# A change to a kernel

A Trainium2 kernel in Tile for eight cores. Each change is traced through the code before it is run; then its result is given, and at the end why.

## The inputs

From the reference program:

~~~python
D_MODEL = 1024
BATCH = 1
SEQ = 512
DEPTH = 2
CHUNK = 64
N_A_LAYERS = DEPTH // 2
N_B_LAYERS = DEPTH - N_A_LAYERS
EPS = 1e-6
MA_HEADS = 8
MA_QK = 64
MA_V = D_MODEL // MA_HEADS
MA_CONV = 4
MA_QK_COLS = 2 * MA_HEADS * MA_QK
MA_PROJ = MA_QK_COLS + 2 * D_MODEL + 2 * MA_HEADS
SB_HEADS = 16
SB_DIM = D_MODEL // SB_HEADS
SB_BLOCK = 128
PEER_HEADS = 8
PEER_NKEYS = 128
PEER_EXPERTS = PEER_NKEYS * PEER_NKEYS
PEER_QDIM = 256
PEER_TOPK = 16
PEER_BLOCK = 128
kernel_name = 'hybrid_mlstm_stickbreaking_peer'
_drawn_inputs = setup_float32
def setup_float32(seed: int = 0) -> dict:
    key = jax.random.key(0)
    ks = jax.random.split(key, 24)
    f32 = jnp.float32
    d = D_MODEL
    def nrm(k, shape, scale):
        return jax.random.normal(k, shape, f32) * scale
    def gain(k, shape):
        return 1.0 + 0.02 * jax.random.normal(k, shape, f32)
    if_base = jnp.concatenate([jnp.zeros((MA_HEADS,), f32), jnp.linspace(3.0, 6.0, MA_HEADS, dtype=f32)])
    return {
        'x': nrm(ks[0], (BATCH, SEQ, d), 1.0),
        'c': nrm(ks[1], (BATCH, d), 1.0),
        'ada_w': nrm(ks[2], (DEPTH, d, 6 * d), 0.5 * d ** -0.5),
        'ada_b': nrm(ks[3], (DEPTH, 6 * d), 0.01),
        'norm_mix_g': gain(ks[4], (DEPTH, d)),
        'norm_ffn_g': gain(ks[5], (DEPTH, d)),
        'ma_w_in': nrm(ks[6], (N_A_LAYERS, d, MA_PROJ), d ** -0.5),
        'ma_conv_w': nrm(ks[7], (N_A_LAYERS, MA_CONV, MA_QK_COLS), MA_CONV ** -0.5),
        'ma_b_if': if_base + nrm(ks[8], (N_A_LAYERS, 2 * MA_HEADS), 0.1),
        'ma_hnorm_g': gain(ks[9], (N_A_LAYERS, MA_HEADS, MA_V)),
        'ma_w_out': nrm(ks[10], (N_A_LAYERS, d, d), d ** -0.5),
        'kv_ada_w': nrm(ks[11], (d, 2 * d), 0.5 * d ** -0.5),
        'kv_ada_b': nrm(ks[12], (2 * d,), 0.01),
        'kv_norm_g': gain(ks[13], (d,)),
        'kv_w': nrm(ks[14], (d, 2 * d), d ** -0.5),
        'k_norm_g': gain(ks[15], (SB_DIM,)),
        'sb_w_q': nrm(ks[16], (N_B_LAYERS, d, d), d ** -0.5),
        'sb_q_norm_g': gain(ks[17], (N_B_LAYERS, SB_DIM)),
        'sb_w_out': nrm(ks[18], (N_B_LAYERS, d, d), d ** -0.5),
        'peer_w_q': nrm(ks[19], (DEPTH, d, PEER_HEADS * PEER_QDIM), d ** -0.5),
        'peer_sub_keys': nrm(ks[20], (DEPTH, 2, PEER_NKEYS, PEER_QDIM // 2), (PEER_QDIM // 2) ** -0.5),
        'peer_u': nrm(ks[21], (DEPTH, PEER_EXPERTS, d), d ** -0.5),
        'peer_v': nrm(ks[22], (DEPTH, PEER_EXPERTS, d), PEER_HEADS ** -0.5),
    }
def setup_float32(seed=0):
    import zlib
    import numpy as np
    out = dict(_drawn_inputs(seed))
    spreads = {}
    factors = {'ada_b': 3.67,
     'norm_mix_g': 7.136,
     'norm_ffn_g': 4.581,
     'ma_hnorm_g': 8.0,
     'kv_ada_b': 8.0,
     'kv_norm_g': 8.0,
     'k_norm_g': 8.0,
     'sb_q_norm_g': 8.0}
    for name, (base, spread) in spreads.items():
        noise = np.random.default_rng([zlib.crc32(name.encode()), seed]).standard_normal(out[name].shape)
        drawn = base * np.exp(spread * noise) if base else spread * noise
        out[name] = __import__('jax').numpy.asarray(drawn.astype(out[name].dtype))
    for name, factor in factors.items():
        out[name] = (out[name] * factor).astype(out[name].dtype)
    return out
def setup_inputs():
    return {k: jnp.asarray(v).astype(jnp.bfloat16) for k, v in setup_float32(0).items()}
~~~

## The kernel

This version passes the check below. Parts that the changes do not touch are left out, as marked.

~~~python
from concourse import mybir, bass
from concourse.kernels.custom_comms.mesh import (
    tile_mesh_allgather_device,
    tile_mesh_alltoall_device,
    tile_mesh_reducescatter_device,
)
DEBUG = False
RG = [list(range(8))]
BF = mybir.dt.bfloat16
F16 = mybir.dt.float16
F32 = mybir.dt.float32
I32 = mybir.dt.int32
ALU = mybir.AluOpType
ACT = mybir.ActivationFunctionType
AX = mybir.AxisListType
EPS = 1e-6
LNEXP = "natural_log_exp_and_others"
GELU = "gelu_and_others"
E8 = ("core_a", "core_b", "hbm")
def input_shard_spec():
    return {
        "kv_ada_w": (None, E8),
        "kv_ada_b": (E8,),
        "ma_hnorm_g": (None, E8, None),
        "sb_w_q": (None, None, E8),
        "peer_u": (None, E8, None),
        "peer_v": (None, E8, None),
    }
def kernel(tc, ins, outs):
    nc = tc.nc
    pid = nc.partition_id()
    V, S, T, P = nc.vector, nc.scalar, nc.tensor, nc.gpsimd
    ld = nc.sync.dma_start
    def dbg(name, ap):
        if DEBUG:
            d = nc.dram_tensor("dbg_" + name, list(ap.shape), ap.dtype)
            nc.sync.dma_start(out=d[tuple(slice(None) for _ in ap.shape)], in_=ap)
    from contextlib import ExitStack
    DI = mybir.DependencyInfo
    NOSYNC = DI(mybir.DependencyClass.NoSync, mybir.DependencyReason.DATA)
    SYNC = DI(mybir.DependencyClass.Sync, mybir.DependencyReason.DATA)
    tabs = {"pre": None, "cur": []}
    def use_set(name):
        p = S.preload_act_table_set(name)
        for i in tabs["cur"]:
            tc.add_manual_dep(p.ins, i.ins.name, NOSYNC, reason="table set order")
        if tabs["pre"] is not None:
            tc.add_manual_dep(p.ins, tabs["pre"].ins.name, NOSYNC, reason="table set order")
        tabs["pre"], tabs["cur"] = p, []
    def tact(*a, **k):
        i = S.activation(*a, **k)
        tc.add_manual_dep(i.ins, tabs["pre"].ins.name, NOSYNC, reason="table set order")
        tabs["cur"].append(i)
        return i
    def behind(i, j):
        tc.add_manual_dep(i.ins, j.ins.name, NOSYNC, reason="issue order")
        return i
    last, nxt = {}, {}
    chain = []
    def bulk(out, in_):
        i = ld(out=out, in_=in_)
        depth = nxt.get("depth", 4)
        if nxt.get("gate"):
            tc.add_manual_dep(i.ins, nxt["gate"].pop().ins.name, SYNC, reason="prefetch after the exchange")
        if len(chain) < depth:
            tc.add_manual_dep(i.ins, last["gs"].ins.name, SYNC, reason="prefetch after the all-gather")
        else:
            tc.add_manual_dep(i.ins, chain[-depth].ins.name, SYNC, reason="prefetch depth")
        chain.append(i)
        return i
    with ExitStack() as top:
# ... lines 72 to 77 left out
        def bank(name, tag, dt=F32, shape=(128, 512)):
            return (ps4 if tag == "mm" else ps).tile(list(shape), dt, name=name, tag=tag)
        stc = const.tile([8, 128], BF, name="stc")
        ld(out=stc[:], in_=ins["c"][0].rearrange("(k p) -> k p", p=128))
        st = const.tile([128, 128], BF, name="st")
        V.memset(st[:], 0.0)
        part_a, part_b, part_1 = bass.ds(pid * 256, 256), bass.ds(pid * 512 + 2048, 512), bass.ds(pid * 768, 768)
        aw = big.tile([128, 8, 1024], BF, name="aw", tag="wq0")
# ... lines 86 to 90 left out
        idf = const.tile([128, 128], F32, name="idf")
        P.memset(idf[:], 0.0)
        P.affine_select(out=idf[:], in_=idf[:], compare_op=ALU.not_equal, fill=1.0, base=0, pattern=[[-1, 128]], channel_multiplier=1)
        idb = const.tile([128, 128], BF, name="idb")
        V.tensor_copy(out=idb[:], in_=idf[:])
        idh = const.tile([128, 128], F16, name="idh")
        V.tensor_copy(out=idh[:], in_=idf[:])
# ... lines 98 to 101 left out
        bif = const.tile([1, 16], BF, name="bif")
        ldp(out=bif[:], in_=ins["ma_b_if"][:, :])
        warm = const.tile([128, 512], BF, name="warm")
        V.memset(warm[:], 0.5)
        def warm_up(n, after=None):
            for _ in range(n):
                pw = bank("pw", "u")
                m = T.matmul(pw[:], lhsT=warm[:, 0:128], rhs=warm[:], start=True, stop=True)
                if after is not None:
                    behind(m, after)
        warm_up(4)
        pair = const.tile([128, 128], F32, name="pair")
        onesf = const.tile([128, 128], F32, name="onesf")
        V.memset(onesf[:], 1.0)
        one_row = onesf[0:1, :]
        one16 = const.tile([1, 512], F16, name="one16")
        V.memset(one16[:], 1.0)
        epsc = const.tile([128, 1], F32, name="epsc")
        V.memset(epsc[:], EPS)
        cols = const.tile([128, 128], F32, name="cols")
        cols2 = const.tile([128, 128], F32, name="cols2")
        adaG = [const.tile([128, 48], F32, name="adaG0"), const.tile([128, 48], F32, name="adaG1")]
        adaK = const.tile([128, 16], F32, name="adaK")
        cs2 = const.tile([128, 8, 2], F16, name="cs2")
        a1k = const.tile([128, 8], F32, name="a1k")
        adaG1 = const.tile([128, 8, 8], F32, name="adaGx")
        kTs = const.tile([128, 2, 2, 128], BF, name="kTs")
        wout = big.tile([128, 8, 1024], BF, name="wout", tag="wout")
        uT = big.tile([128, 8, 2048], BF, name="uT", tag="uT")
        w1 = big.tile([128, 8, 384], BF, name="w1")
        wq1, wkv = w1[:, :, 0:128], w1[:, :, 128:384]
        ws1 = w1[:].bitcast(F16)
        x_own = res.tile([128, 512], F32, name="x_own")
        def u_load(L, t, es):
            for e in es:
                bulk(out=t[:, e, :], in_=ins["peer_u"][L][e * 128 : (e + 1) * 128, :])
        def src(un, e):
            if not isinstance(un, list):
                return un[:, e]
            return un[2][:, e - 11] if e >= 11 else un[e // 8][:, e % 8]
        def u_transpose(un, uT, es, after=None, eng=lambda e: V if e % 2 else S, cafter=None, vafter=None, tags=("u", "u")):
# ... lines 143 to 157 left out
        def ada_cols(wt, nb, bias, name, after=None):
            pa = bank("pa" + name, "u", F32, (128, nb, 2))
            for b in range(nb):
                for k in range(8):
                    m = T.matmul(pa[:, b, :], lhsT=wt[:, k, b * 128 : (b + 1) * 128], rhs=cs2[:, k, :], start=k == 0, stop=k == 7)
                    if after is not None:
                        behind(m, after)
            o = const.tile([128, nb], F32, name="ada_o" + name)
            V.tensor_add(out=o[:], in0=pa[:, :, 0], in1=bias[:, 0:nb])
            last["ada"] = V.tensor_add(out=o[:], in0=o[:], in1=pa[:, :, 1])
            last["pa"] = m
            return o
        def rstd_of(pool, ssq, n, name):
            r = pool.tile(list(ssq.shape), F32, name=name)
            np_ = ssq.shape[0]
            tact(r[:], ssq, ACT.Ln, bias=epsc[0:np_, :], scale=1.0 / n)
            tact(r[:], r[:], ACT.Exp, scale=-0.5)
            return r
        def fill_behind(n, i):
            pw = bank("pw", "t")
            for _ in range(n):
                last["fill"] = behind(T.matmul(pw[:], lhsT=warm[:, 0:128], rhs=warm[:], start=True, stop=True), i)
        mixer_engines = {mybir.EngineType.PE, mybir.EngineType.Activation, mybir.EngineType.DVE}
        def filler(n, tag="t"):
            pw = bank("pw", tag)
            for _ in range(n):
                T.matmul(pw[:], lhsT=warm[:, 0:128], rhs=warm[:], start=True, stop=True)
        def own_norm_T(pool, name, fill=0, mid=None):
            junk = pool.tile([128, 512], F32, name="junk" + name, tag="X0")
            ssq = pool.tile([128, 1], F32, name="ssq" + name, tag="ssq")
# ... lines 188 to 196 left out
            xn = pool.tile([128, 512], F32, name="xn" + name, tag="X1")
            V.tensor_scalar(xn[:], x_own[:], r[:], None, ALU.mult)
            pts = [bank("pT" + name, "mm", F32, (128, 2, 2, 64)) for _ in range(2)]
            for k in range(4):
# ... lines 201 to 204 left out
        def out_proj_residual(pool, yA, w, g, name, after=None):
            py = bank("py" + name, "mm")
            for k in range(8):
                for n in range(2):
                    last["py"] = T.matmul(py[64 * n : 64 * n + 64, :], lhsT=yA[:, k, :], rhs=w[:, k, n * 512 : (n + 1) * 512], start=k == 0, stop=k == 7)
                    if after is not None:
                        behind(last["py"], after)
            tmp = pool.tile([128, 512], F32, name="tmp" + name, tag="X3")
            V.tensor_mul(out=tmp[:], in0=py[:], in1=g[:])
            V.tensor_add(out=x_own[:], in0=x_own[:], in1=tmp[:])
        def v_load(L):
            t = bv.tile([128, 16, 1024], BF, name="vv", tag="vv")
            vs = ins["peer_v"][L].rearrange("(i j) d -> j i d", j=128)
            for i in range(16):
                bulk(out=t[:, i : i + 1, :], in_=vs[:, i : i + 1, :])
            return t
        A = [adaG[0][:], adaG[1][:]]
        rows_d = [nc.dram_tensor("gate_rows%d" % L, [2, 1024], F32) for L in range(2)]
        def gate_rows(L, dep=None, ld=ld):
            g1 = res.tile([128, 512], F32, name="g1_%d" % L, tag="g1")
            g2 = res.tile([128, 1024], F32, name="g2_%d" % L, tag="g2")
            ws = [ld(out=rows_d[L][i].rearrange("(k p) -> p k", p=128), in_=A[L][:, c : c + 8]) for i, c in enumerate((16, 40))]
            if dep is not None:
                for w in ws:
                    tc.add_manual_dep(w.ins, dep.ins.name, SYNC, reason="after the exchange")
            for n in range(2):
                r = ld(out=g1[64 * n : 64 * n + 64, :], in_=rows_d[L][0:1, n * 512 : (n + 1) * 512].to_broadcast([64, 512]))
                tc.add_manual_dep(r.ins, ws[0].ins.name, SYNC, reason="row written")
            r = ld(out=g2[:], in_=rows_d[L][1:2, :].to_broadcast([128, 1024]))
            tc.add_manual_dep(r.ins, ws[1].ins.name, SYNC, reason="row written")
            nxt["g1"], nxt["g2"] = g1, g2
        with tc.sbuf_pool(name="m0", bufs=1) as m0:
            xnat = m0.tile([128, 4, 1024], BF, name="xnat")
# ... lines 238 to 240 left out
            w4 = m0.tile([128, 8, 384], BF, name="w4")
            wg16 = m0.tile([128, 8, 16], BF, name="wg16")
            hng = m0.tile([128, 128], BF, name="hng")
            xob = m0.tile([128, 512], BF, name="xob")
            kn = m0.tile([128, 2, 2, 128], BF, name="kn")
            un0 = bv.tile([128, 16, 1024], BF, name="un0", tag="vv")
            pcc = bank("pcc", "u", BF, (128, 8))
            i_pcc = T.transpose(pcc[:], stc[:], idb[0:8, 0:8])
            ccol = m0.tile([128, 8], F32, name="ccol")
            V.tensor_copy(out=ccol[:], in_=pcc[:])
            sc = m0.tile([128, 8], F32, name="sc")
            i_sc = tact(sc[:], ccol[:], ACT.Exp, scale=-1.0)
            V.tensor_scalar(sc[:], sc[:], 1.0, None, ALU.add)
            V.reciprocal(sc[:], sc[:])
            V.tensor_mul(out=sc[:], in0=sc[:], in1=ccol[:])
# ... lines 256 to 259 left out
            abc = m0.tile([128, 12], F32, name="abc")
# ... lines 261 to 265 left out
            def later(i):
                tc.add_manual_dep(i.ins, last["ada"].ins.name, SYNC, reason="issue order")
                return i
# ... lines 269 to 283 left out
            st2 = const.tile([128, 128], BF, name="st2")
# ... lines 285 to 288 left out
            for h in range(2):
                ldp(out=st2[80:81, 64 * h : 64 * h + 64], in_=ins["sb_q_norm_g"][:, :])
                ldp(out=st2[81:82, 64 * h : 64 * h + 64], in_=ins["k_norm_g"][:].unsqueeze(0))
            headones = const.tile([128, 128], BF, name="headones")
            later(V.memset(headones[:], 0.0))
            for h in range(2):
                later(V.memset(headones[64 * h : 64 * h + 64, 64 * h : 64 * h + 64], 1.0))
            negones = const.tile([128, 128], F16, name="negones")
            later(V.memset(negones[:], -1.0))
            negtri = const.tile([128, 128], F16, name="negtri")
            later(P.affine_select(out=negtri[:], in_=negones[:], compare_op=ALU.is_gt, fill=0.0, base=0, pattern=[[-1, 128]], channel_multiplier=1))
            drop = const.tile([128, 128], F16, name="drop")
            later(P.memset(drop[:], 0.0))
            later(P.affine_select(out=drop[:], in_=drop[:], compare_op=ALU.is_gt, fill=-30000.0, base=0, pattern=[[1, 128]], channel_multiplier=-1))
            strict01 = const.tile([128, 128], F16, name="strict01")
            later(V.memset(strict01[:], 1.0))
            later(P.affine_select(out=strict01[:], in_=strict01[:], compare_op=ALU.is_gt, fill=0.0, base=0, pattern=[[1, 128]], channel_multiplier=-1))
            utri = const.tile([128, 128], F32, name="utri")
            later(P.affine_select(out=utri[:], in_=onesf[:], compare_op=ALU.is_ge, fill=0.0, base=0, pattern=[[1, 128]], channel_multiplier=-1))
            iota_i = const.tile([128, 128], I32, name="iota_i")
            later(P.iota(iota_i[:], pattern=[[1, 128]], base=0, channel_multiplier=0))
            rank_i = const.tile([128, 112], I32, name="rank_i")
            later(P.iota(rank_i[:, 0:64], pattern=[[1, 64]], base=0, channel_multiplier=0))
            later(P.iota(rank_i[:, 64:112].rearrange("p (a b) -> p a b", b=4), pattern=[[16, 12], [1, 4]], base=64, channel_multiplier=0))
            iota8 = const.tile([128, 128, 8], F16, name="iota8")
            later(P.tensor_copy(out=iota8[:], in_=iota_i[:].unsqueeze(2).to_broadcast([128, 128, 8])))
            nhalf = const.tile([128, 1], F32, name="nhalf")
            later(P.memset(nhalf[:], -0.5))
            pc = bank("pc", "t", BF, (128, 128))
            last["pa"] = behind(T.transpose(pc[:], st[:], idb[:]), last["pa"])
            behind(V.tensor_copy(out=cols[:], in_=pc[:]), last["ada"])
            xT = m0.tile([128, 8, 512], BF, name="xT")
            ssq = m0.tile([128, 4], F32, name="ssq0")
            for a in range(4):
                pt = bank("px", "mm", BF, (128, 8, 128))
                for k in range(8):
                    last["px"] = behind(T.transpose(pt[:, k, :], xnat[:, a, k * 128 : (k + 1) * 128], idb[:]), last["pa"])
                jk = m0.tile([128, 1024], BF, name="jk", tag="jk%d" % (a % 2))
                if a % 2:
                    behind(S.copy(out=xT[:, :, a * 128 : (a + 1) * 128], in_=pt[:]), i_sc)
                    behind(V.scalar_tensor_tensor(jk[:], xnat[:, a, :], 1.0, xnat[:, a, :], ALU.mult, ALU.mult, accum_out=ssq[:, a : a + 1]), last["ada"])
                else:
                    behind(V.tensor_copy(out=xT[:, :, a * 128 : (a + 1) * 128], in_=pt[:]), last["ada"])
                    behind(S.activation(jk[:], xnat[:, a, :], ACT.Square, accum_out=ssq[:, a : a + 1]), i_sc)
            rs0 = m0.tile([128, 4], F32, name="rs0")
            lnm = m0.tile([128, 4], F32, name="lnm")
            tact(lnm[:], ssq[:], ACT.Ln, bias=epsc[:], scale=1.0 / 1024.0)
            tact(rs0[:], lnm[:], ACT.Exp, scale=-0.5)
            wgf = m0.tile([128, 8, 2], F32, name="wgf")
            later(V.tensor_copy(out=wgf[:, :, 0:1], in_=wg16[:, :, bass.ds(pid, 1)]))
            later(V.tensor_copy(out=wgf[:, :, 1:2], in_=wg16[:, :, bass.ds(pid + 8, 1)]))
            gb = m0.tile([1, 2], F32, name="gbias")
            later(V.tensor_copy(out=gb[:, 0:1], in_=bif[:, bass.ds(pid, 1)]))
            later(V.tensor_copy(out=gb[:, 1:2], in_=bif[:, bass.ds(pid + 8, 1)]))
            lnc = m0.tile([128, 1], F32, name="lnc")
            V.memset(lnc[:], -2.772588722239781)
            qkp = m0.tile([128, 515], F32, name="qkp")
            v1 = m0.tile([128, 4, 129], F16, name="v1")
            V.memset(v1[:, :, 128:129], 1.0)
            zrow = m0.tile([128, 512], F32, name="zrow", tag="ce")
            later(P.memset(zrow[:], 0.0))
            cmask = m0.tile([128, 128], F32, name="cmask")
            later(P.memset(cmask[:], 0.0))
            later(P.affine_select(out=cmask[:], in_=cmask[:], compare_op=ALU.is_ge, fill=1e30, base=0, pattern=[[1, 128]], channel_multiplier=-1))
            m0_sched = tc.manual_schedule(engines=mixer_engines)
            m0_sched.__enter__()
            filler(4)
            gs = m0.tile([128, 8], F32, name="gs")
            last["gs"] = V.scalar_tensor_tensor(gs[:], A0[:, 8:16], 1.0, cols[:, 16:24], ALU.add, ALU.mult)
            u_load(0, un0, range(8))
            wo0 = ins["ma_w_out"][0].rearrange("(k p) e -> p k e", p=128)
            for k in range(8):
                bulk(out=wout[:, k : k + 1, :], in_=wo0[:, k : k + 1, :])
            wgx = m0.tile([128, 8, 2], F32, name="wgx")
            V.tensor_mul(out=wgx[:], in0=wgf[:], in1=gs[:].unsqueeze(2).to_broadcast([128, 8, 2]))
            wsum = m0.tile([128, 1], F32, name="wsum")
            wg4 = m0.tile([128, 8, 4], F16, name="wg4")
            V.tensor_copy(out=wg4[:, :, 0:2], in_=wgx[:])
            V.tensor_sub(out=wg4[:, :, 2:4], in0=wgx[:], in1=wg4[:, :, 0:2])
            sh16 = m0.tile([128, 8], F16, name="sh16")
            V.tensor_copy(out=sh16[:], in_=A0[:, 0:8])
            w4s = m0.tile([128, 8, 384], F16, name="w4s")
            def scale(k, c0, c1, eng):
                if eng is S:
                    S.activation(w4s[:, k, c0:c1], w4[:, k, c0:c1], ACT.Copy, scale=gs[:, k : k + 1])
                else:
                    V.tensor_scalar(w4s[:, k, c0:c1], w4[:, k, c0:c1], gs[:, k : k + 1], None, ALU.mult)
            pgb = bank("pgb", "u", F32, (1, 2))
            for k in range(8):
                T.matmul(pgb[:], lhsT=A0[:, k : k + 1], rhs=wgf[:, k, :], start=k == 0, stop=k == 7)
            pR = bank("pR", "u")
            for a in range(4):
                T.matmul(pR[:, a * 128 : (a + 1) * 128], lhsT=rs0[:, a : a + 1].to_broadcast([128, 128]), rhs=idf[:], start=True, stop=True)
            Rb = m0.tile([128, 512], F32, name="Rb")
            S.copy(out=Rb[:], in_=pR[:])
            pg = bank("pg", "t", F32, (128, 4, 4))
            for a in range(4):
                for k in range(8):
                    T.matmul(pg[:, a, :], lhsT=xT[:, k, a * 128 : (a + 1) * 128], rhs=wg4[:, k, :], start=k == 0, stop=k == 7)
            gbr = m0.tile([1, 2], F32, name="gbr")
            V.tensor_add(out=gbr[:], in0=gb[:], in1=pgb[:])
            pgB = bank("pgB", "u", F32, (128, 2))
            T.matmul(pgB[:], lhsT=one_row, rhs=gbr[:], start=True, stop=True)
            for k in range(8):
                scale(k, 0, 128, V)
            pbq = bank("pbq", "u", F32, (128, 1))
            for k in range(8):
                T.matmul(pbq[:], lhsT=w4[:, k, 0:128], rhs=sh16[:, k : k + 1], start=k == 0, stop=k == 7)
            pq = bank("pq", "mm")
            for k in range(8):
                T.matmul(pq[:], lhsT=w4s[:, k, 0:128], rhs=xT[:, k, :], start=k == 0, stop=k == 7)
            g4 = m0.tile([128, 4, 4], F32, name="g4")
            V.tensor_mul(out=g4[:], in0=pg[:], in1=rs0[:].unsqueeze(2).to_broadcast([128, 4, 4]))
            gt = m0.tile([128, 4, 2], F32, name="gt")
            V.tensor_add(out=gt[:], in0=g4[:, :, 0:2], in1=g4[:, :, 2:4])
            V.tensor_add(out=gt[:], in0=gt[:], in1=pgB[:].unsqueeze(1).to_broadcast([128, 4, 2]))
            ft = gt[:, :, 1]
            fe = m0.tile([128, 4], F32, name="fe")
            S.activation(fe[:], ft, ACT.Abs)
            tact(fe[:], fe[:], ACT.Exp, scale=-1.0)
            tact(fe[:], fe[:], ACT.Ln, bias=1.0)
            V.reduce_sum(wsum[:], cols[:, 64:68], axis=AX.X)
            V.tensor_scalar(qkp[:, 0:3], pbq[:].to_broadcast([128, 3]), -1.0, None, ALU.mult)
            V.tensor_mul(out=wsum[:], in0=wsum[:], in1=pbq[:])
            for k in (0, 1, 2, 3):
                scale(k, 128, 384, V)
            for k in (4, 5):
                scale(k, 128, 384, S)
            lf = m0.tile([128, 4], F32, name="lf")
            V.scalar_tensor_tensor(lf[:], ft, 0.0, fe[:], ALU.min, ALU.subtract)
            pF = bank("pF", "t", F32, (128, 4))
            T.matmul(pF[:], lhsT=utri[:], rhs=lf[:], start=True, stop=False)
            for b in range(3):
                T.matmul(pF[:, b + 1 : 4], lhsT=onesf[:], rhs=lf[:, b : b + 1].to_broadcast([128, 3 - b]), start=False, stop=b == 2)
            V.tensor_mul(out=qkp[:, 3:515], in0=pq[:], in1=Rb[:])
            cv = m0.tile([128, 512], F32, name="cv")
            V.tensor_scalar(cv[:], qkp[:, 0:512], cols[:, 64:65], wsum[:], ALU.mult, ALU.add)
            Fc = m0.tile([128, 4], F32, name="Fc")
            V.tensor_copy(out=Fc[:], in_=pF[:])
            gcol = m0.tile([128, 4], F32, name="gcol")
            V.tensor_sub(out=gcol[:], in0=gt[:, :, 0], in1=Fc[:])
            pG = bank("pGb", "t")
            for a in range(4):
                T.matmul(pG[:, a * 128 : (a + 1) * 128], lhsT=gcol[:, a : a + 1].to_broadcast([128, 128]), rhs=idf[:], start=True, stop=True)
            pab = bank("pab", "u", F32, (128, 4, 2))
            for b in range(4):
                for k in range(8):
                    T.matmul(pab[:, b, :], lhsT=aw[:, k, 256 + b * 128 : 384 + b * 128], rhs=cs2[:, k, :], start=k == 0, stop=k == 7)
            for i in range(1, 3):
                V.scalar_tensor_tensor(cv[:], qkp[:, i : i + 512], cols[:, 64 + i : 65 + i], cv[:], ALU.mult, ALU.add)
            for k in (6, 7):
                scale(k, 128, 384, S)
            Mb = m0.tile([128, 512], F32, name="Mb")
            V.tensor_tensor_scan(Mb[:], zrow[:], pG[:], 0.0, ALU.add, ALU.max)
            V.scalar_tensor_tensor(cv[:], qkp[:, 3:515], cols[:, 67:68], cv[:], ALU.mult, ALU.add)
            ce = m0.tile([128, 512], F32, name="ce", tag="ce")
            V.tensor_scalar(ce[:], cv[:], -44.0, None, ALU.max)
            dg = m0.tile([128, 4, 128], F32, name="dg")
            P.tensor_add(out=dg[:], in0=Mb[:].rearrange("p (a t) -> p a t", t=128), in1=cmask[:].unsqueeze(1).to_broadcast([128, 4, 128]))
            Ds = [m0.tile([128, 512 - a * 128], F32, name="D%d" % a, tag=["jk0", "jk1", "D2", "D3"][a]) for a in range(4)]
            V.tensor_copy(out=x_own[:], in_=xob[:])
            a0b = m0.tile([128, 4], F32, name="a0b")
            V.tensor_add(out=a0b[:], in0=pab[:, :, 0], in1=abc[:, 2:6])
            V.tensor_add(out=a0b[:], in0=a0b[:], in1=pab[:, :, 1])
            tile_mesh_allgather_device(tc, adaG[0][:, 16:48].rearrange("p (r b) -> p r b", b=4), a0b[:], "R p f -> S p R f", replica_groups=RG)
            gate_rows(0, ld=ldp)
            so = m0.tile([128, 4, 128], F32, name="so")
            def vo_evac(a, pv, j):
                V.scalar_tensor_tensor(v1[:, a, 0:128], pv[:, j, 0:128], rs0[:, a : a + 1], Bv[:, 0:128], ALU.mult, ALU.add)
                V.scalar_tensor_tensor(so[:, a, :], pv[:, j, 128:256], rs0[:, a : a + 1], Bv[:, 128:256], ALU.mult, ALU.add)
            pB = bank("pB", "u", F32, (128, 256))
            for k in range(8):
                T.matmul(pB[:], lhsT=sh16[:, k : k + 1].to_broadcast([128, 128]), rhs=w4[:, k, 128:384], start=k == 0, stop=k == 7)
            Bv = m0.tile([128, 256], F32, name="Bv")
            S.copy(out=Bv[:], in_=pB[:])
            pvs = []
            for a2 in range(2):
                pv = bank("pv", "mm", F32, (128, 2, 256))
                pvs.append(pv)
                for j in range(2):
                    a = 2 * a2 + j
                    for k in range(8):
                        last["pv"] = T.matmul(pv[:, j, :], lhsT=xT[:, k, a * 128 : (a + 1) * 128], rhs=w4s[:, k, 128:384], start=k == 0, stop=k == 7)
            tact(Ds[0][:, 128:512], Mb[:, 128:], ACT.Exp, bias=gcol[:, 0:1], scale=-1.0)
            tact(ce[:], ce[:], ACT.Exp, scale=-1.0)
            tact(ce[:], ce[:], ACT.Ln, bias=1.0)
            tact(ce[:], ce[:], ACT.Exp, scale=-1.0)
            pMc = bank("pMc", "t", F32, (128, 4))
            for a in range(4):
                T.matmul(pMc[:, a : a + 1], lhsT=Mb[0:1, a * 128 : (a + 1) * 128], rhs=one_row[:, 0:1], start=True, stop=True)
            for a in range(2):
                vo_evac(a, pvs[0], a)
            qT = m0.tile([64, 512], F16, name="qT")
            kT = m0.tile([64, 512], F16, name="kT")
            V.tensor_mul(out=kT[:], in0=cv[64:128, :], in1=ce[64:128, :])
            V.tensor_mul(out=qT[:], in0=cv[0:64, :], in1=ce[0:64, :])
            for a in range(2):
                vo_evac(2 + a, pvs[1], a)
            V.tensor_scalar(so[:], so[:], -1.0, 44.0, ALU.mult, ALU.min)
            dbg("qT", qT[:])
            dbg("kT", kT[:])
            for a in range(4):
                w = 512 - a * 128
                tact(Ds[a][:, 0:128], dg[:, a, :], ACT.Exp, bias=gcol[:, a : a + 1], scale=-1.0)
                if a in (1, 2):
                    tact(Ds[a][:, 128:w], Mb[:, (a + 1) * 128 :], ACT.Exp, bias=gcol[:, a : a + 1], scale=-1.0)
            Ws = []
            for a in range(4):
                w = 512 - a * 128
                pS = bank("pS", "mm")
                T.matmul(pS[:, 0:w], lhsT=kT[:, a * 128 : (a + 1) * 128], rhs=qT[:, a * 128 : 512], start=True, stop=True)
                W = m0.tile([128, w], F16, name="W%d" % a)
                V.scalar_tensor_tensor(W[:], pS[:, 0:w], 1.0 / 128.0, Ds[a][:], ALU.mult, ALU.mult)
                Ws.append(W)
            u_transpose(un0, uT, range(0, 1), eng=lambda e: S)
            mcol = m0.tile([128, 4], F32, name="mcol")
            V.tensor_add(out=mcol[:], in0=Fc[:], in1=pMc[:])
            emc = m0.tile([128, 4], F32, name="emc")
            tact(emc[:], mcol[:], ACT.Exp, bias=lnc[:], scale=-1.0)
            tact(so[:], so[:], ACT.Exp)
            tact(so[:], so[:], ACT.Ln, bias=1.0)
            tact(so[:], so[:], ACT.Exp, scale=-1.0)
            P.tensor_mul(out=so[:], in0=so[:], in1=hng[:].unsqueeze(1).to_broadcast([128, 4, 128]))
            yT = m0.tile([128, 8, 64], F16, name="yT")
            pns = [bank("pn", "mm", F32, (128, 2, 129)) for _ in range(2)]
            for b in range(4):
                for a in range(b + 1):
                    T.matmul(pns[b // 2][:, b % 2, :], lhsT=Ws[a][:, (b - a) * 128 : (b - a + 1) * 128], rhs=v1[:, a, :], start=a == 0, stop=a == b)
            den = m0.tile([128, 4], F32, name="den")
            for j in range(2):
                V.tensor_copy(out=den[:, 2 * j : 2 * j + 2], in_=pns[j][:, :, 128])
            rec = m0.tile([128, 4], F32, name="rec")
            V.scalar_tensor_tensor(rec[:], den[:], -1.0, den[:], ALU.mult, ALU.max)
            V.tensor_max(out=rec[:], in0=rec[:], in1=emc[:])
            V.reciprocal(rec[:], rec[:])
            u_transpose(un0, uT, range(1, 3), eng=lambda e: V)
            sq = m0.tile([128, 4], F32, name="sq")
            filler(3, "u")
            for b in range(4):
                jk2 = m0.tile([128, 128], F32, name="jk2", tag="jk2")
                S.activation(jk2[:], pns[b // 2][:, b % 2, 0:128], ACT.Square, scale=rec[:, b : b + 1], accum_out=sq[:, b : b + 1])
            tact(sq[:], sq[:], ACT.Ln, bias=epsc[:], scale=1.0 / 128.0)
            tact(sq[:], sq[:], ACT.Exp, scale=-0.5)
            V.tensor_mul(out=rec[:], in0=rec[:], in1=sq[:])
            pyTs = [bank("pyT", "t", F16, (128, 256)) for _ in range(2)]
            for b in range(4):
                yb = m0.tile([128, 128], F16, name="yb%d" % b)
                V.scalar_tensor_tensor(yb[:], pns[b // 2][:, b % 2, 0:128], rec[:, b : b + 1], so[:, b, :], ALU.mult, ALU.mult)
                last["pyT"] = T.transpose(pyTs[b // 2][:, (b % 2) * 128 : (b % 2 + 1) * 128], yb[:], idh[:])
                if b in (2, 3):
                    j = b - 2
                    V.tensor_copy(out=yT[:, 4 * j : 4 * j + 4].rearrange("p r t -> p (r t)"), in_=pyTs[j][:])
            dbg("yT", yT[:])
            yA = m0.tile([128, 8, 64], F16, name="yA")
            tile_mesh_alltoall_device(tc, yA[:], yT[:], replica_groups=RG)
            pc2 = bank("pc2", "t", BF, (128, 128))
# ... lines 545 to 553 left out
            wqh = big.tile([128, 8, 256], BF, name="wqh", tag="wq0")
            bulk(out=wqh[:], in_=ins["peer_w_q"][0].rearrange("(k p) e -> p k e", p=128)[:, :, bass.ds(pid * 256, 256)])
            aw1 = big.tile([128, 8, 1024], BF, name="aw1", tag="wq1")
# ... lines 557 to 565 left out
            def ada1(b0, b1, after):
                for b in range(b0, b1):
                    for k in range(8):
                        m = behind(T.matmul(pa1[:, b, :], lhsT=aw1[:, k, b * 128 : (b + 1) * 128], rhs=cs2[:, k, :], start=k == 0, stop=k == 7), after)
                return m
# ... lines 571 to 573 left out
        def peer(L, wq, uT, vv, mid, after_p, after_q, before2, tail, next_set):
            with tc.sbuf_pool(name="p%d" % L, bufs=1) as p:
                kT = kTs[:, L]
                gs2 = p.tile([128, 8], F32, name="gs2")
                V.scalar_tensor_tensor(gs2[:], A[L][:, 32:40], 1.0, cols2[:, 32 + 8 * L : 40 + 8 * L], ALU.add, ALU.mult)
                pT = own_norm_T(p, "f%d" % L, 2 if L == 0 else 5, None if L else mid)
                use_set(GELU)
                h2 = p.tile([128, 8, 64], F16, name="h2")
# ... lines 582 to 584 left out
                h2f = p.tile([128, 2, 2, 64], F32, name="h2f", tag="X3")
                V.tensor_mul(out=h2f[:], in0=pT[0][:], in1=gv[:, 0:2].unsqueeze(3).to_broadcast([128, 2, 2, 64]))
                V.tensor_add(out=h2v[:, 0:2], in0=h2f[:], in1=sv[:, 0:2].unsqueeze(3).to_broadcast([128, 2, 2, 64]))
                for n in range(2):
                    last["h2v"] = V.tensor_scalar(h2v[:, 2, n], pT[1][:, 0, n], gs2[:, n * 4 + 2 : n * 4 + 3], A[L][:, 26 + n * 4 : 27 + n * 4], ALU.mult, ALU.add)
                for k in range(3, 4):
                    for n in range(2):
                        last["h2s"] = S.activation(h2v[:, k, n], pT[1][:, k - 2, n], ACT.Identity, scale=gs2[:, n * 4 + k : n * 4 + k + 1], bias=A[L][:, 24 + n * 4 + k : 25 + n * 4 + k])
                hG = p.tile([128, 8, 8, 64], F16, name="hG", tag="hG")
                tile_mesh_allgather_device(tc, hG[:].rearrange("p r k t -> p r (k t)"), h2[:].rearrange("p k t -> p (k t)"), "R p f -> S p R f", replica_groups=RG)
                dbg("h2_%d" % L, h2[:])
                with tc.manual_schedule(engines={mybir.EngineType.PE, mybir.EngineType.Activation}):
                    qT = p.tile([128, 16, 64], F16, name="qTp", tag="X2")
                    pSs = [bank("pSp", "t", F32, (128, 4, 128)) for _ in range(2)]
                    def scores():
                        for hh in range(2):
                            for c in range(4):
                                for s in range(2):
                                    T.matmul(pSs[c // 2][64 * hh : 64 * hh + 64, (c % 2) * 2 + s, :], lhsT=qT[:, hh * 8 + c * 2 + s, :], rhs=kT[:, s, :], start=True, stop=True)
                    pqs = [bank("pqp", "mm") for _ in range(2)]
                    if L == 0:
                        after_p(-1)
                        qx = p.tile([128, 8, 2, 64], F16, name="qx", tag="X3")
# ... lines 608 to 621 left out
                    act = p.tile([128, 16, 4, 8, 16], F16, name="act")
                    def phase1(i0, i1, pre=lambda i: None):
                        for i in range(i0, i1):
                            pre(i)
                            pa = bank("pact", "mm", F32, (128, 512))
                            for k in range(8):
                                T.matmul(pa[:].rearrange("p (r t) -> p r t", t=64), lhsT=uT[:, k, i * 128 : (i + 1) * 128], rhs=hG[:, :, k, :], start=k == 0, stop=k == 7)
                            tact(act[:, i].rearrange("p k r t -> p r k t"), pa[:].rearrange("p (r k t) -> p r k t", r=8, k=4), ACT.Gelu)
                    phase1(0, 1 if L else 2, after_p)
                    scores()
                    phase1(1 if L else 2, 5 if L else 6, after_p)
                    sp = p.tile([128, 8, 128], F32, name="sp", tag="X0")
                    sp2 = p.tile([128, 8, 128], F32, name="sp2", tag="X1")
                    vt = p.tile([128, 8, 16], F32, name="vt")
                    for g in range(2):
                        V.scalar_tensor_tensor(sp[:, 4 * g : 4 * g + 4].bitcast(I32), pSs[g][:].bitcast(I32), -128, iota_i[:].unsqueeze(1).to_broadcast([128, 4, 128]), ALU.bitwise_and, ALU.bitwise_or)
                        for c in range(4 * g, 4 * g + 4):
                            V.max(vt[:, c, 0:8], sp[:, c, :])
                            V.match_replace(sp2[:, c, :], vt[:, c, 0:8], sp[:, c, :], -3e38)
                            V.max(vt[:, c, 8:16], sp2[:, c, :])
                    v4 = vt[:].rearrange("p (c s) a -> p c s a", s=2)
                    cand = p.tile([128, 4, 112], F32, name="cand", tag="X2")
# ... lines 644 to 646 left out
                    c2 = p.tile([128, 4, 112], F32, name="c2", tag="X3")
                    w = p.tile([128, 4, 16], F32, name="w")
                    for c in range(4):
                        V.max(w[:, c, 0:8], cand[:, c, :])
                        V.match_replace(c2[:, c, :], w[:, c, 0:8], cand[:, c, :], -3e38)
                        V.max(w[:, c, 8:16], c2[:, c, :])
                    ii = p.tile([128, 2, 16, 4], I32, name="ii")
                    V.tensor_single_scalar(ii[:].rearrange("p s a c -> p c s a"), v4.bitcast(I32), 127, ALU.bitwise_and)
                    ih = p.tile([128, 2, 16, 4], F16, name="ih")
                    V.tensor_copy(out=ih[:], in_=ii[:])
                    ai = p.tile([128, 2, 16, 4], I32, name="ai")
# ... lines 658 to 660 left out
                    ah = p.tile([128, 2, 64], F16, name="ah")
                    V.tensor_copy(out=ah[:].rearrange("p s (k c) -> p s k c", c=4), in_=ai[:])
                    cat = p.tile([128, 3, 64], F16, name="cat")
                    d = p.tile([128, 4, 16], F32, name="d")
                    V.tensor_sub(out=d[:], in0=w[:], in1=w[:, :, 0:1].to_broadcast([128, 4, 16]))
                    tact(d[:], d[:], ACT.Tanh, scale=0.5)
                    first = 10 if L else 11
                    phase1(5 if L else 6, first - 1, after_p)
                    for s in range(2):
                        oh = p.tile([128, 16, 64], F16, name="oh", tag="X%d" % s)
# ... lines 671 to 676 left out
                    e1 = p.tile([128, 4, 16], F32, name="e1")
                    V.tensor_scalar(e1[:], d[:], -1.0, 1.0, ALU.mult, ALU.add)
                    V.reciprocal(e1[:], e1[:])
                    V.scalar_tensor_tensor(d[:], d[:], 1.0, e1[:], ALU.add, ALU.mult)
                    z = p.tile([128, 4], F32, name="z")
                    V.reduce_sum(z[:], d[:], axis=AX.X)
# ... lines 683 to 689 left out
                    sc = p.tile([128, 3, 64], F16, name="scT")
                    V.tensor_copy(out=sc[:], in_=pc[:])
                    Gr, Gss, Gpair = [], {}, []
                    def gates(g, after=None):
                        pc_, q2 = g // 2, g % 2
                        if not q2:
                            Gss[pc_] = p.tile([128, 8, 16, 16], F16, name="Gs", tag="Gs%d" % (pc_ % 2))
                        Gs = Gss[pc_]
                        ts = slice(g * 8, g * 8 + 8)
                        Aq = p.tile([128, 128, 8], F16, name="Aq", tag="X%d" % (2 * q2))
                        Bq = p.tile([128, 128, 8], F16, name="Bq", tag="X%d" % (2 * q2 + 1))
# ... lines 701 to 711 left out
                        if q2:
                            if pc_ % 2 == 0:
                                Gpair.append(p.tile([128, 2, 8, 16, 16], F16, name="Gr%d" % pc_, tag="Gr%d" % pc_))
                            G = Gpair[-1][:, pc_ % 2]
# ... lines 716 to 725 left out
                def weigh(k):
                    W = act[:, :, k]
                    for i0 in range(0, 16, 4):
                        last["w"] = V.tensor_mul(out=W[:, i0 : i0 + 4], in0=W[:, i0 : i0 + 4], in1=Gr[k].rearrange("p r i t -> p i r t")[:, i0 : i0 + 4])
# ... lines 730 to 732 left out
                D = p.tile([128, 512], F16, name="D")
                for k in range(4):
                    W = act[:, :, k]
                    for n in range(2):
# ... lines 737 to 746 left out
                        pt = p.tile([128, 512], F16, name="pt", tag="pt%d" % n)
                        last["pt"] = V.tensor_mul(out=pt[:], in0=po[:], in1=nxt["g2"][:, n * 512 : (n + 1) * 512])
                        if k == 0 and n == 1:
                            behind(last["pt"], w1_end)
                        tile_mesh_reducescatter_device(tc, D[64 * n + 16 * k : 64 * n + 16 * k + 16, :], pt[:], "R (S a) n -> S a n", replica_groups=RG, op=ALU.add)
                    tail(p, k, D)
                dbg("D%d" % L, D[:])
        kvw = ins["kv_w"][:, :].rearrange("(k p) e -> p k e", p=128)
        def after_q0():
            nxt["v"] = v_load(0)
            tile_mesh_allgather_device(tc, adaG1[:], a1k[:], "R p f -> S p R f", replica_groups=RG)
            V.tensor_copy(out=adaG[1][:].rearrange("p (r b) -> p r b", b=6), in_=adaG1[:, :, 0:6])
            V.tensor_copy(out=adaK[:].rearrange("p (r b) -> p r b", b=2), in_=adaG1[:, :, 6:8])
            nxt["un"] = [big.tile([128, 8, 1024], BF, name="un1%d" % i, tag="wq%d" % i) for i in range(2)]
            for i in range(2):
                for e in range(3 if i else 8):
                    bulk(out=nxt["un"][i][:, e, :], in_=ins["peer_u"][1][(i * 8 + e) * 128 : (i * 8 + e + 1) * 128, :])
        def fold1(p):
            gq = res.tile([128, 8], F32, name="gq")
            gqi = V.scalar_tensor_tensor(gq[:], A[1][:, 8:16], 1.0, cols[:, 24:32], ALU.add, ALU.mult)
            gk = res.tile([128, 8], F32, name="gk")
            gki = V.scalar_tensor_tensor(gk[:], adaK[:, 8:16], 1.0, cols2[:, 48:56], ALU.add, ALU.mult)
            for i in (gqi, gki):
                behind(i, last["pt"])
            shq = res.tile([128, 8], F16, name="shq")
            V.tensor_copy(out=shq[:], in_=A[1][:, 0:8])
            shk = res.tile([128, 8], F16, name="shk")
# ... lines 774 to 779 left out
            brow1 = res.tile([1, 384], F16, name="brow1")
            S.copy(out=brow1[:], in_=pb1[:])
            for k in range(8):
                V.tensor_scalar(ws1[:, k, 0:128], wq1[:, k, :], gq[:, k : k + 1], None, ALU.mult)
                V.tensor_scalar(ws1[:, k, 128:384], wkv[:, k, :], gk[:, k : k + 1], None, ALU.mult)
            qg = res.tile([128, 1], F32, name="qg")
            V.tensor_scalar(qg[:], cols2[:, 80:81], 0.125, None, ALU.mult)
            nxt["m1"] = (brow1, qg)
            nxt["uT1"] = big.tile([128, 8, 2048], BF, name="uT_1", tag="uT")
        def tail0(p, k, D):
            if k == 3:
                V.tensor_add(out=x_own[:], in0=x_own[:], in1=D[:])
                dbg("x0p", x_own[:])
        def u0_mid(pm):
            fill_behind(2, ada1(5, 8, pm))
            for b0, b1, bias in ((0, 6, cols[:, 6:12]), (6, 8, cols2[:, 12:14])):
                V.tensor_add(out=a1k[:, b0:b1], in0=pa1[:, b0:b1, 0], in1=bias)
                V.tensor_add(out=a1k[:, b0:b1], in0=a1k[:, b0:b1], in1=pa1[:, b0:b1, 1])
        def u0_step(i):
# ... lines 799 to 803 left out
            if i == 3:
# ... lines 805 to 807 left out
                nxt["wout"] = big.tile([128, 8, 1024], BF, name="wout_1", tag="wout")
# ... lines 809 to 815 left out
        with tc.sbuf_pool(name="m1", bufs=1) as m1:
            pT = own_norm_T(m1, "m1", 5, lambda pm: fill_behind(5, pm))
            xh = m1.tile([128, 8, 64], F16, name="xh")
# ... lines 819 to 821 left out
            xG = m1.tile([128, 8, 8, 64], F16, name="xG")
# ... lines 823 to 830 left out
            def proj(j, k0, k1):
                for k in range(k0, k1):
                    last["proj"] = T.matmul(pps[j][:].rearrange("p (r t) -> p r t", t=64), lhsT=ws1[:, k, j * 128 : (j + 1) * 128], rhs=xG[:, :, k, :], start=False, stop=k == 7)
# ... lines 834 to 836 left out
            unc = m1.tile([128, 5, 1024], BF, name="unc")
# ... lines 838 to 840 left out
            wq1_ = [big.tile([128, 4, 2048], BF, name="wq_1%d" % i, tag="wq%d" % i) for i in range(2)]
# ... lines 842 to 846 left out
            for j in range(2):
                pp = pps[j]
                sq = m1.tile([128, 512], BF, name="sq%d" % j)
# ... lines 850 to 854 left out
                rs = m1.tile([128, 512], F32, name="rsq%d" % j)
                tact(rs[:], pss[:], ACT.Ln, bias=epsc[:], scale=1.0 / 64.0)
                tact(rs[:], rs[:], ACT.Exp, scale=-0.5)
                o = m1.tile([128, 512], F16, name="qkT%d" % j)
                V.scalar_tensor_tensor(o[:], pp[:], cols2[:, 81:82] if j else qg[:], rs[:], ALU.mult, ALU.mult)
                qkT.append(o)
            use_set("softplus")
            vT = m1.tile([128, 512], F16, name="vT")
# ... lines 863 to 868 left out
            def drops(i):
                pz.append(bank("pz", "t" if i % 3 == 1 else "mm"))
                o = 0
                for j, (h, a) in enumerate(packs[i]):
                    home[h, a] = (i, o)
                    T.matmul(pz[i][:, o : o + 128], lhsT=idh[:], rhs=drop[:], start=j == 0, stop=False, skip_group_check=True)
                    o += 512 - 128 * a
            def zs(i):
                w = width[i % 3]
                sp.append(m1.tile([128, 512], F16, name="sp%d" % i))
                ls.append(m1.tile([128, 512], F16, name="ls%d" % i))
                spf = m1.tile([128, 512], F32, name="spf%d" % i)
                aT.append(m1.tile([128, 512], F16, name="aT%d" % i))
                for h, a in packs[i]:
                    o = home[h, a][1]
                    hp = slice(64 * h, 64 * h + 64)
                    for c0, c1 in ((0, 128), (128, 512 - 128 * a)):
                        if c1 > c0:
                            T.matmul(pz[i][:, o + c0 : o + c1], lhsT=qkT[1][hp, a * 128 : (a + 1) * 128], rhs=qkT[0][hp, a * 128 + c0 : a * 128 + c1], start=False, stop=True, skip_group_check=True)
                tact(spf[:, 0:w], pz[i][:, 0:w], ACT.Softplus)
                V.tensor_sub(out=ls[i][:, 0:w], in0=pz[i][:, 0:w], in1=spf[:, 0:w])
                (V if i < 3 else P).tensor_copy(out=sp[i][:, 0:w], in_=spf[:, 0:w])
# ... lines 891 to 902 left out
            vn = m1.tile([128, 4, 128], F16, name="vn")
# ... lines 904 to 915 left out
            for i in range(6):
                tact(aT[i][:, 0 : width[i % 3]], pz[i][:, 0 : width[i % 3]], ACT.Exp)
            po = bank("po1", "mm")
            for h in range(2):
# ... lines 920 to 922 left out
            oT = m1.tile([128, 8, 64], F16, name="oT")
            V.tensor_copy(out=oT[:].rearrange("p r t -> p (r t)"), in_=po[:])
            dbg("oT", oT[:])
            oA = m1.tile([128, 8, 64], F16, name="oA")
# ... lines 927 to 934 left out
        def tail1(f, k, D):
            if k % 2 == 0:
                return
            hb = k // 2
            xo = f.tile([64, 512], BF, name="xo%d" % hb, tag="X%d" % hb)
            for n in range(2):
                r = slice(64 * n + 32 * hb, 64 * n + 32 * hb + 32)
                V.tensor_add(out=xo[32 * n : 32 * n + 32, :], in0=x_own[r, :], in1=D[r, :])
            xa = f.tile([64, 8, 512], BF, name="xall%d" % hb, tag=["hG", "Gr0"][hb])
            tile_mesh_allgather_device(tc, xa[:], xo[:], "R p f -> S p R f", replica_groups=RG)
            for n in range(2):
                (nc.scalar if n else nc.sync).dma_start(out=outs[0][0].rearrange("(r h t) (n f) -> h n t r f", h=2, t=32, n=2)[hb, n], in_=xa[32 * n : 32 * n + 32])
        peer(1, wq1_, nxt["uT1"], lambda: v1_, lambda: None, lambda i: None, lambda: None, lambda p: None, tail1, LNEXP)
~~~

## The check

Each version is built for the chip and then run in the instruction-level simulator with its race detector on. The run must end, and the outputs must be finite and agree with the reference within bounds. A version can fail by a data race, a semaphore race, a deadlock, NaN or inf, wrong values, a read of memory that it has not written, or a refusal by the build. The simulator fills memory that was never written with NaN and refuses most reads of bytes that still belong to an earlier tile. Tile gives a tile its slot at its first write; tiles of one tag take their slots in the order in which the code first writes them, while other ready work may be reordered; a deadlock over slots is found when the kernel is built.

## Change 1, to the kernel above

~~~diff
--- before.py
+++ after.py
@@ -438,11 +438,11 @@
                 V.scalar_tensor_tensor(cv[:], qkp[:, i : i + 512], cols[:, 64 + i : 65 + i], cv[:], ALU.mult, ALU.add)
             for k in (6, 7):
                 scale(k, 128, 384, S)
+            V.scalar_tensor_tensor(cv[:], qkp[:, 3:515], cols[:, 67:68], cv[:], ALU.mult, ALU.add)
+            ce = m0.tile([128, 512], F32, name="ce")
+            V.tensor_scalar(ce[:], cv[:], -44.0, None, ALU.max)
             Mb = m0.tile([128, 512], F32, name="Mb")
             V.tensor_tensor_scan(Mb[:], zrow[:], pG[:], 0.0, ALU.add, ALU.max)
-            V.scalar_tensor_tensor(cv[:], qkp[:, 3:515], cols[:, 67:68], cv[:], ALU.mult, ALU.add)
-            ce = m0.tile([128, 512], F32, name="ce", tag="ce")
-            V.tensor_scalar(ce[:], cv[:], -44.0, None, ALU.max)
             dg = m0.tile([128, 4, 128], F32, name="dg")
             P.tensor_add(out=dg[:], in0=Mb[:].rearrange("p (a t) -> p a t", t=128), in1=cmask[:].unsqueeze(1).to_broadcast([128, 4, 128]))
             Ds = [m0.tile([128, 512 - a * 128], F32, name="D%d" % a, tag=["jk0", "jk1", "D2", "D3"][a]) for a in range(4)]
@@ -459,6 +459,9 @@
             pB = bank("pB", "u", F32, (128, 256))
             for k in range(8):
                 T.matmul(pB[:], lhsT=sh16[:, k : k + 1].to_broadcast([128, 128]), rhs=w4[:, k, 128:384], start=k == 0, stop=k == 7)
+            tact(ce[:], ce[:], ACT.Exp, scale=-1.0)
+            tact(ce[:], ce[:], ACT.Ln, bias=1.0)
+            tact(ce[:], ce[:], ACT.Exp, scale=-1.0)
             Bv = m0.tile([128, 256], F32, name="Bv")
             S.copy(out=Bv[:], in_=pB[:])
             pvs = []
@@ -470,18 +473,15 @@
                     for k in range(8):
                         last["pv"] = T.matmul(pv[:, j, :], lhsT=xT[:, k, a * 128 : (a + 1) * 128], rhs=w4s[:, k, 128:384], start=k == 0, stop=k == 7)
             tact(Ds[0][:, 128:512], Mb[:, 128:], ACT.Exp, bias=gcol[:, 0:1], scale=-1.0)
-            tact(ce[:], ce[:], ACT.Exp, scale=-1.0)
-            tact(ce[:], ce[:], ACT.Ln, bias=1.0)
-            tact(ce[:], ce[:], ACT.Exp, scale=-1.0)
             pMc = bank("pMc", "t", F32, (128, 4))
             for a in range(4):
                 T.matmul(pMc[:, a : a + 1], lhsT=Mb[0:1, a * 128 : (a + 1) * 128], rhs=one_row[:, 0:1], start=True, stop=True)
-            for a in range(2):
-                vo_evac(a, pvs[0], a)
             qT = m0.tile([64, 512], F16, name="qT")
             kT = m0.tile([64, 512], F16, name="kT")
             V.tensor_mul(out=kT[:], in0=cv[64:128, :], in1=ce[64:128, :])
             V.tensor_mul(out=qT[:], in0=cv[0:64, :], in1=ce[0:64, :])
+            for a in range(2):
+                vo_evac(a, pvs[0], a)
             for a in range(2):
                 vo_evac(2 + a, pvs[1], a)
             V.tensor_scalar(so[:], so[:], -1.0, 44.0, ALU.mult, ALU.min)
~~~

### Trace

1. Hunks in order.
 - Hunk 1: the final conv step `cv ... cols[:, 67:68]`, the `ce` tile and its `max` move above `Mb` and the scan. The tile line loses `tag="ce"`. It touches `cv`, `ce`, `zrow`, `pG` and pool tag "ce" of `m0`.
 - Hunk 2: the three `tact(ce...)` move ahead of the `S.copy` into `Bv`. It touches `ce` and bank `pB` (tag "u").
 - Hunk 3: those three leave their place after `Ds[0]`. `kT`/`qT` products move before `vo_evac(0..1, pvs[0])`. It touches `pvs` banks (tag "mm"), `v1`, `so`.

2. Hunk 1, data. `cv` takes its seed from `cols[:, 64:65]`, then i = 1, then i = 2, then the moved step with `qkp[:, 3:515]`. All are vector instructions in the same relative order, so the value is unchanged. `qkp[:, 3:515]` was written earlier by `V.tensor_mul(out=qkp[:, 3:515], in0=pq[:], in1=Rb[:])`. Operand shapes are [128, 512] in SBUF with a [128, 1] scalar, as before. The clamp at -44 still reads finished `cv`; the semaphores for these come from Tile.

3. Hunk 1, slot of `ce`. Which slot does it get now?
 `m0` is opened with `bufs=1`. The earlier tile is `zrow = m0.tile([128, 512], F32, name="zrow", tag="ce")`, first written by `later(P.memset(zrow[:], 0.0))`, before the manual schedule. Its last reader is `V.tensor_tensor_scan(Mb[:], zrow[:], pG[:], 0.0, ...)`.
 The new line is `ce = m0.tile([128, 512], F32, name="ce")`. Here an omitted tag defaults to the name of the tile. Is that the variable or the `name` argument? `W = m0.tile([128, w], F16, name="W%d" % a)` keeps four W tiles live at bufs=1, which fits only a tag from `name`. For this line both are "ce", so the ambiguity does not matter: the tag is "ce" either way. Deleting the argument therefore does not separate `ce` from `zrow`; they still share one 2 KiB slot.

4. Consequence by hand. The order of vector instructions in the changed part is: conv step i = 1, i = 2, step 67, `V.tensor_scalar(ce...)`, scan, then the `x_own` copy.
 `ce` takes its slot at its first write, the `tensor_scalar`. The one slot of "ce" belongs to `zrow` from its memset until all of `zrow`'s accessors are done, and the scan is one of them.
 So the `tensor_scalar` needs the scan finished.
 Can the scan run first? Both are on DVE, and the block is inside `tc.manual_schedule(engines=mixer_engines)`, where `mixer_engines` lists PE, Activation and DVE, so DVE follows the written order. The scan stands behind the `tensor_scalar`; ScalarE/VectorE queues are strict FIFO in the Trainium skill's PSUM page, so nothing passes it on the engine either.
 The cycle is: `ce` write waits for release of `zrow`; release waits for scan; scan waits behind the `ce` write. In the old text the scan preceded the `ce` write and the release could happen.

5. Could the cycle instead show as an early overwrite of `zrow`? The slot is handed out only after release, so `ce` cannot land on live bytes; the scan would not read wrong zeros. The result is a slot deadlock found while building.

6. Hunk 2. The activation engine order becomes Exp, Ln, Exp of `ce`, then `S.copy` to `Bv`, then Exp into `Ds[0]`. `ce`'s only producer is the vector clamp, which does not depend on `Bv`. `vo_evac` needs `Bv`, and it stands later on the vector engine than the clamp. No new cycle arises here. All three `tact` calls stay behind `tabs["pre"]`, so the table set is unchanged.

7. Hunk 3. `kT` reads `cv[64:128]` and `ce[64:128]`; `qT` reads the lower halves; both inputs of each product start in the same quadrant (64 or 0). `ce`'s last Exp is issued earlier than before on the activation engine. `vo_evac(0)` and `vo_evac(1)` follow, then 2 and 3, so both `pv` banks are still read in order and `so` is complete before its `min` at 44. A later `pS` bank of tag "mm" may wait for `pv` releases, and those evacuations do not read `pS`; this closes.

8. Left-out lines between 86 and 283 do not alter `zrow` or the scan as printed; the left-out helper parts are not needed for the verdict.

9. Weighing. Data order in hunks 2 and 3 holds. The one fault is the slot of tag "ce": the default name re-creates the sharing while the write moved ahead of `zrow`'s last read on the same manually ordered engine. It holds on every schedule, so the build is expected to stop on a deadlock. The remaining doubt is whether an untagged tile could receive a private slot, in which case only 2 KiB is added and the version would run.

Verdict before the run: it deadlocks (chance of passing: 17 in 100).

### Result

The version deadlocked.

~~~text
concourse.bass_interp.DeadlockException: Deadlock detected!
Tile ce_550 (needed by I-551, InstTensorScalarPtr from kernel.py::443) is waiting for a slot of tag 'ce' (without tag= or offset=, a tile's tag is its name) of pool 'm0' (bufs=1); all of that tag's slots are held by zrow_355.
If the tiles on a line above must be live at the same time, raise bufs= for their tag or give some of them another tag.
Core 0, ins I-553, InstTensorScalarPtr from kernel.py::445 deadlocked waiting for instruction I-551, InstTensorScalarPtr from kernel.py::443 to start in instruction I-553
Core 0, ins I-555, InstTensorTensor from kernel.py::447 deadlocked waiting for instruction I-553, InstTensorScalarPtr from kernel.py::445 to complete in instruction I-555
Core 0, ins I-560, InstTensorCopy from kernel.py::449 deadlocked waiting for instruction I-553, InstTensorScalarPtr from kernel.py::445 to start in instruction I-560
Core 0, ins I-562, InstTensorTensor from kernel.py::451 deadlocked waiting for instruction I-560, InstTensorCopy from kernel.py::449 to start in instruction I-562
Core 0, ins I-563, InstTensorTensor from kernel.py::452 deadlocked waiting for instruction I-562, InstTensorTensor from kernel.py::451 to complete in instruction I-563
Core 0, ins I-568, InstRemoteDMABroadcastHostgenTriggerAnt from custom_comms/mesh.py::144 deadlocked waiting for instruction I-563, InstTensorTensor from kernel.py::452 to complete in instruction I-568
Core 0, ins I-569, InstRemoteWaitInc from custom_comms/mesh.py::156 deadlocked waiting for instruction I-568, InstRemoteDMABroadcastHostgenTriggerAnt from custom_comms/mesh.py::144 to complete in instruction I-569
Core 0, ins I-572, InstDMACopy from kernel.py::226 deadlocked waiting for instruction I-569, InstRemoteWaitInc from custom_comms/mesh.py::156 to complete in instruction I-572
[cut]
~~~

## Trying a fix

Steps 3 and 4 found it: I-551 at line 443 is the clamp, which wants slot 'ce' from zrow_355, while I-553 at line 445, the scan that still reads `zrow`, waits for I-551 to start. `ce` needs an already dead slot; `Rb` has equal size and its last printed reader, the `qkp` product, comes earlier.

~~~diff
--- before.py
+++ after.py
@@ -440,5 +440,5 @@
                 scale(k, 128, 384, S)
             V.scalar_tensor_tensor(cv[:], qkp[:, 3:515], cols[:, 67:68], cv[:], ALU.mult, ALU.add)
-            ce = m0.tile([128, 512], F32, name="ce")
+            ce = m0.tile([128, 512], F32, name="ce", tag="Rb")
             V.tensor_scalar(ce[:], cv[:], -44.0, None, ALU.max)
             Mb = m0.tile([128, 512], F32, name="Mb")
~~~

`Rb` is written by `S.copy` and last read in the printed code by the product into `qkp[:, 3:515]`, both before the clamp, so its 2 KiB slot frees without the scan. `zrow` keeps slot "ce" alone, and the pool total stays the same. The risks are a later use of `Rb` in a left-out line and a hidden cycle from the moved activations or evacuations; the printed engine orders show neither. Chance of passing: 92 in 100.

The patched version passed the check.

The run confirms that `Rb`'s slot serves and that hunks 1 to 3 pass together; it proves none of the moves alone, and the patched version was not run on a chip. The patch cures the fault for the check and gives up no move. It adds no wait, since the clamp already depends on the `qkp` product through `cv`. "`ce` needs an already dead slot" is too strong: an unshared slot would also break the cycle, if 2 KiB fits.

## Why change 1 failed

The deciding rule is in the message: without tag= or offset=, a tile's tag is its name. Deleting `tag="ce"` from a tile named "ce" therefore separated nothing, and the first write of `ce` still had to wait for the last reader of `zrow`, now written behind it on an engine kept in written order. Before the change the same sharing was safe because the scan stood ahead of that write.

On a chip. The build stops while the instructions are being ordered, so no program exists and nothing reaches a chip.

The trace in hindsight. Steps 3 and 4 decided it, and both hold. The 2 KiB slot recounts right (512 × 4 bytes).

Step 3 inferred from the `W` tiles that the default tag comes from `name`, and step 9 left open whether an untagged tile gets a private slot. The message settles both: the tag is the name, and the tile shares. Step 8 set the left-out lines aside without seeing them; the message names only `zrow` as holder. The trace named no second fault, and the patched version passes with the moves of all three hunks kept.

To carry over. When an edit moves a tile's first write ahead of the last read of a tile that shares its single slot, on an engine kept in written order, check both tiles' effective tags. Deleting `tag=` from a tile without offset= changes nothing when the tile's name equals the old tag.
